# A change to a kernel

A Trainium2 kernel in raw Bass. Each change is traced through the code before it is run; then its result is given, and at the end why.

## The inputs

From the reference program:

~~~python
D_MODEL = 1024
BATCH = 1
SEQ = 512
DEPTH = 2
N_A_LAYERS = DEPTH // 2
N_B_LAYERS = DEPTH - N_A_LAYERS
GLA_HEADS = 4
GLA_DK = D_MODEL // 2 // GLA_HEADS
GLA_DV = D_MODEL // GLA_HEADS
GLA_GATE_RANK = 16
GLA_GATE_NORM = 16.0
GLA_CHUNK = 64
FOX_HEADS = 16
FOX_DH = D_MODEL // FOX_HEADS
FOX_BLOCK = 128
N_EXPERTS = 16
N_GROUPS = 4
EXPERTS_PER_GROUP = N_EXPERTS // N_GROUPS
TOP_K = 2
D_EXPERT = D_MODEL // 2
ALPHA = float((2 * DEPTH) ** 0.25)
BETA = float((8 * DEPTH) ** -0.25)
LN_EPS = 1e-5
RMS_EPS = 1e-6
kernel_name = "yoco_gla_fox_grouped_moe_deepnorm"
_drawn_inputs = setup_inputs
def setup_inputs(seed: int = 0) -> dict:
    key = jax.random.key(seed)
    ks = jax.random.split(key, 24)
    def nrm(k, shape, scale):
        return jax.random.normal(k, shape, jnp.float32) * scale
    HK = GLA_HEADS * GLA_DK
    HV = GLA_HEADS * GLA_DV
    FD = FOX_HEADS * FOX_DH
    s_in = D_MODEL ** -0.5
    x = nrm(ks[0], (BATCH, SEQ, D_MODEL), 1.0)
    gla_w_in = jnp.concatenate([
        nrm(ks[1], (N_A_LAYERS, D_MODEL, 2 * HK), s_in),
        nrm(ks[2], (N_A_LAYERS, D_MODEL, HV), s_in * BETA),
        nrm(ks[3], (N_A_LAYERS, D_MODEL, HV + GLA_GATE_RANK), s_in),
    ], axis=-1)
    gla_w_gk = nrm(ks[4], (N_A_LAYERS, GLA_GATE_RANK, HK), GLA_GATE_RANK ** -0.5)
    gla_b_gk = nrm(ks[5], (N_A_LAYERS, HK), 0.1)
    gla_norm_g = 1.0 + nrm(ks[6], (N_A_LAYERS, GLA_DV), 0.02)
    gla_w_out = nrm(ks[7], (N_A_LAYERS, HV, D_MODEL), (HV ** -0.5) * BETA)
    kv_w = jnp.concatenate([
        nrm(ks[8], (D_MODEL, FD), s_in),
        nrm(ks[9], (D_MODEL, FD), s_in * BETA),
        nrm(ks[10], (D_MODEL, FOX_HEADS), s_in),
    ], axis=-1)
    forget_bias = jax.random.uniform(ks[11], (FOX_HEADS,), jnp.float32, minval=1.0, maxval=4.0)
    fox_w_qg = nrm(ks[12], (N_B_LAYERS, D_MODEL, 2 * FD), s_in)
    fox_w_out = nrm(ks[13], (N_B_LAYERS, FD, D_MODEL), (FD ** -0.5) * BETA)
    router_w = nrm(ks[14], (D_MODEL, N_EXPERTS), s_in)
    router_bias = nrm(ks[15], (N_EXPERTS,), 0.01)
    moe_w_gate = nrm(ks[16], (DEPTH, N_EXPERTS, D_MODEL, D_EXPERT), s_in)
    moe_w_up = nrm(ks[17], (DEPTH, N_EXPERTS, D_MODEL, D_EXPERT), s_in)
    moe_w_down = nrm(ks[18], (DEPTH, N_EXPERTS, D_EXPERT, D_MODEL), (D_EXPERT ** -0.5) * BETA)
    ln_g = 1.0 + nrm(ks[19], (DEPTH, 2, D_MODEL), 0.02)
    ln_b = nrm(ks[20], (DEPTH, 2, D_MODEL), 0.02)
    return {"x": x, "gla_w_in": gla_w_in, "gla_w_gk": gla_w_gk, "gla_b_gk": gla_b_gk,
            "gla_norm_g": gla_norm_g, "gla_w_out": gla_w_out, "kv_w": kv_w,
            "forget_bias": forget_bias, "fox_w_qg": fox_w_qg, "fox_w_out": fox_w_out,
            "router_w": router_w, "router_bias": router_bias, "moe_w_gate": moe_w_gate,
            "moe_w_up": moe_w_up, "moe_w_down": moe_w_down, "ln_g": ln_g, "ln_b": ln_b}
def setup_inputs(seed=0):
    import zlib
    import numpy as np
    out = dict(_drawn_inputs(seed))
    spreads = {}
    factors = {'gla_norm_g': 2.938}
    for name, (base, spread) in spreads.items():
        noise = np.random.default_rng([zlib.crc32(name.encode()), seed]).standard_normal(out[name].shape)
        drawn = base * np.exp(spread * noise) if base else spread * noise
        out[name] = __import__('jax').numpy.asarray(drawn.astype(out[name].dtype))
    for name, factor in factors.items():
        out[name] = (out[name] * factor).astype(out[name].dtype)
    return out
~~~

## The kernel

This version passes the check below. Parts that the changes do not touch are left out, as marked.

~~~python
from contextlib import ExitStack
import concourse.bass as bass
from concourse import mybir
F32 = mybir.dt.float32
F32R = mybir.dt.float32r
BF16 = mybir.dt.bfloat16
I32 = mybir.dt.int32
U32 = mybir.dt.uint32
ALU = mybir.AluOpType
ACT = mybir.ActivationFunctionType
AX = mybir.AxisListType
P = 128
BANK = 512
class Steps:
    def __init__(self, sem):
        self.sem, self.n = sem, 0
    def mark(self, ins):
        self.n += 1
        ins.then_inc(self.sem, 1)
    def settle(self, eng):
        eng.wait_ge(self.sem, self.n)
def yoco_trunk(nc, x, gla_w_in, gla_w_gk, gla_b_gk, gla_norm_g, gla_w_out, kv_w, forget_bias, fox_w_qg,
               fox_w_out, router_w, router_bias, moe_w_gate, moe_w_up, moe_w_down, ln_g, ln_b, out):
    _, S, D = x.shape
    DEPTH, E, _, DE = moe_w_gate.shape
    RANK, HK = gla_w_gk.shape[1:]
    DV = gla_norm_g.shape[1]
    HV = gla_w_out.shape[1]
    H_A = HV // DV
    DK = HK // H_A
    H_B = forget_bias.shape[0]
    DH = fox_w_out.shape[1] // H_B
    CH = 64
    GROUPS = 4
    EPG = E // GROUPS
    T = S // P
    TABLES = 6
    K = D // P
    KE = DE // P
    CPT = P // CH
# ... lines 41 to 50 left out
    CHUNKS = 4
    GLA_PIECES = 8
    FOX_PIECES = 10
    gla0, fox0 = 0, GLA_PIECES
# ... lines 55 to 86 left out
    with ctx:
# ... lines 88 to 122 left out
        half = sb("half", [P, T * H_A])
# ... lines 124 to 132 left out
        ps = ctx.enter_context(nc.psum_tensor("ps", [P, 8, BANK], F32))
# ... lines 134 to 144 left out
        q_a, k_a, gk = at(0, H_A, S), at(2048, H_A, S), at(4096, T, HK)
        mix = at(6144, T, HV)
        e_bc, k_inv, k_end = at(10240, 2, S), at(11264, 2, S), at(12288, 2, S)
        k_tok, att, states = at(13312, T, P), at(13824, T, P), at(14336, 2 * T, DV)
        gr_in, wgk = at(16384, S)[0:RANK + 1, :], at(16896, HK)[0:RANK + 1, :]
        normg = at(17536, DV)
        narrow_raw = at(10240, 3, K * E)
        ssq = at(17792, T * H_A)
        rms = at(17808, T * H_A)
        squares = at(17824, DV)
# ... lines 155 to 188 left out
        w_free = sem("w_free")
# ... lines 190 to 196 left out
        ev_act, ev_dve = sem("ev_act"), sem("ev_dve")
# ... lines 198 to 201 left out
        kt_done, kt_ev, att_done, att_ev = sem("kt_done"), sem("kt_ev"), sem("att_done"), sem("att_ev")
        kv_done, st_done, o_done, o_ev, sq_done = (
            sem(n) for n in ("kv_done", "st_done", "o_done", "o_ev", "sq_done"))
# ... lines 205 to 220 left out
        c_copy, c_rank, c_hot, c_tbl, c_idx, c_gat, c_xt, c_xe = (
            sem("cold_" + n) for n in ("copy", "rank", "hot", "tbl", "idx", "gathered", "xt", "xt_ev"))
# ... lines 223 to 234 left out
        KV_BANKS = (4, 2)
# ... lines 236 to 238 left out
        units = []
        def plan(kind, piece, block, engine):
            units.append((kind, piece, block, engine))
        for f in range(H_A):
            plan("qa", gla0, f, "act")
        for f in range(H_A):
            plan("ka", gla0 + 1, f, "dve")
        for p in range(2):
            for t in range(T):
                plan("va", gla0 + 2 + p, (p, t), "act" if t % 2 else "dve")
        U_GLA_TAIL = len(units)
        for p in range(2):
            for t in range(T):
                plan("ga", gla0 + 4 + p, (p, t), "act")
        for t in range(T):
            for p in range(2):
                plan("oa", gla0 + 6 + p, (p, t), "dve")
        U_FOX = len(units)
# ... lines 257 to 259 left out
        U_PAIRS = len(units)
# ... lines 261 to 267 left out
        U_OUT = len(units)
# ... lines 269 to 271 left out
        def unit_of(kind, blk):
            return next(u for u, x_ in enumerate(units) if x_[0] == kind and x_[2] == blk)
# ... lines 274 to 278 left out
        def ends_piece(u):
            return all(x_[1] != units[u][1] for x_ in units[u + 1:])
# ... lines 281 to 297 left out
        def taken(u):
            e = units[u][3]
            return (ev_act if e == "act" else ev_dve), sum(1 for x_ in units[:u + 1] if x_[3] == e)
        tails = [(U_GLA_TAIL, mix, gate_a, ACT.Silu)]
# ... lines 302 to 325 left out
        def _(sp):
# ... lines 327 to 352 left out
            def experts(L):
                for n in range(HALVES):
# ... lines 355 to 358 left out
                    elif n < RAW_HALVES:
# ... lines 360 to 369 left out
            straight(gla0, [cols(w_in, c) for c in range(6)] + [cols(w_out, c) for c in range(2)])
# ... lines 371 to 380 left out
        def _(pool):
            own = Steps(pool_step)
# ... lines 383 to 387 left out
            def settle():
                pool.wait_ge(consts, n_const[0])
# ... lines 390 to 394 left out
            const(pool.memset(half[:, :], -0.5))
            const(pool.memset(att[:, :, :], 0.0))
# ... lines 397 to 402 left out
            settle()
# ... lines 404 to 414 left out
            settle()
            const(pool.affine_select(out=chunk_sums[:, CH:P], in_=chunk_sums[:, CH:P], compare_op=ALU.is_ge,
                                     fill=0.0, base=-CH, pattern=[[0, P - CH]], channel_multiplier=1))
            const(pool.affine_select(out=chunk_sums[:, P:P + CH], in_=chunk_sums[:, P:P + CH],
                                     compare_op=ALU.is_gt, fill=0.0, base=CH, pattern=[[0, CH]],
                                     channel_multiplier=-1))
            def inverse_deviation(N, t):
                pool.wait_ge(ln_stats, N * T + t + 1)
                pool.tensor_tensor(ln_r[:, t, 1:2], ln_r[:, t, 0:1], half[:, 0:1], ALU.pow).then_inc(ln_rstd, 1)
# ... lines 424 to 500 left out
            pool.wait_ge(sq_done, T * H_A)
            pool.wait_ge(rms_in, 1)
            pool.tensor_tensor(rms, ssq, half[:, 0:T * H_A], ALU.pow).then_inc(rms_out, 1)
# ... lines 504 to 524 left out
        def _(pe):
            def transpose_tile(turn, t, src):
                for kk in range(2):
                    if turn != TP_X:
                        pe.wait_ge(tp_dve, 2 * (4 * turn + t) - 1 + kk)
                    elif t == T - 1:
# ... lines 531 to 541 left out
            def unit(u, frees=0, ks=range(K)):
                kind, piece, blk, _ = units[u]
                if ks[0] == 0 and bank_before(u) is not None:
                    pe.wait_ge(*taken(bank_before(u)))
                o = ps[:, bank_of(u), :]
                _, _, lo_slot, hi_slot = mix_piece(piece)
                w_hi, w_lo = (ring_r[:, slot, :].rearrange("p (k n) -> p k n", k=K)
                              for slot in (hi_slot, lo_slot))
                first = u == 0 or all(x_[1] != piece for x_ in units[:u])
                for k in ks:
                    if first and k % (K // CHUNKS) == 0:
                        pe.wait_ge(w_low, CHUNKS * piece + k // (K // CHUNKS) + 1)
                    if kind in ("qa", "ka", "qb", "kb", "gb"):
                        f = slice(blk % 4 * P, (blk % 4 + 1) * P)
                        mm = products(o, (w_hi[:, k, f], w_lo[:, k, f]), hT_block(k, slice(0, S)), k)
                    elif kind == "ob":
                        t = blk[1]
                        if u == U_OUT:
                            pe.wait_ge(o_low, k + 1)
                        left = pair_high(k)[:, t * P:(t + 1) * P], o_lo[:, t, k * P:(k + 1) * P]
                        mm = products(o, left, (w_hi[:, k, :], w_lo[:, k, :]), k)
                    else:
                        t = blk[1]
                        mm = products(o, hT_block(k, slice(t * P, (t + 1) * P)), (w_hi[:, k, :], w_lo[:, k, :]), k)
                if ks[-1] == K - 1:
                    mm.then_inc(proj_done, 1)
                    if frees:
                        marker(frees)
            def marker(frees):
                pe.matmul(ps[:, 7, BANK - 2:BANK], ident[:, :], ident[:, 0:2], start=True, stop=True
                          ).then_inc(w_free, frees)
            def narrow(t, w):
                n = 2 * w.shape[3]
                for k in range(K):
                    for m, part in enumerate(hT_block(k, slice(t * P, (t + 1) * P))):
                        mm = pe.matmul(ps[:, 6, t * n:(t + 1) * n], part,
                                       w[:, k, :, :].rearrange("p a n -> p (a n)"),
                                       start=k == 0 and m == 0, stop=k == K - 1 and m == 1)
                return mm
# ... lines 581 to 586 stand in the diff
                        unit(u0 + T + s, frees=1 if s == T - 1 else 0)
                    if s >= 1:
                        pe.wait_ge(gated, 8 * L + T + s)
                        transpose_tile(TP_MIX[L], s - 1, src)
                for s in range(T + 2):
                    if s < T:
                        pe.wait_ge(tp_dve, 2 * (4 * TP_MIX[L] + s + 1))
                        unit(u0 + 8 + 2 * s)
                        unit(u0 + 9 + 2 * s, frees=2 if s == T - 1 else 0)
                    logits(L, s)
            def logits(L, s):
                if 1 <= s <= T:
                    pe.wait_ge(ln_ready, 2 * L * T + s)
                    transpose_tile(TP_RT[L], s - 1, Hp)
                if s >= 2:
                    pe.wait_ge(tp_dve, 2 * (4 * TP_RT[L] + s - 1))
                    mm = narrow(s - 2, rw)
                    if s == T + 1:
                        mm.then_inc(rt_logits, 1)
            def router(L):
                pe.wait_ge(rt_picked, L + 1)
                for t in range(T):
                    for s in range(t + 1):
                        before = upto_b if s == t else ones_b
                        pe.matmul(ps[:, 6, t * E:(t + 1) * E], before[:, :], picked_b[:, s, :],
                                  start=s == 0, stop=s == t)
                for s in range(T):
                    mm = pe.matmul(ps[:, 6, T * E:(T + 1) * E], ones_b[:, :], picked_b[:, s, :],
                                   start=s == 0, stop=s == T - 1)
                mm.then_inc(rt_ranks, 1)
            def experts(L):
                if L == 0:
                    for s, n in ((c_tbl, 1), (c_xt, 2), (c_gu, 1), (c_ht, 1), (c_y, 1)):
                        pe.sem_inc(s, n)
# ... lines 621 to 721 left out
                                pe.wait_ge(c_he, c + 1)
                                for b in range(2):
                                    for k in range(KE):
                                        mm = pe.matmul(ps[:, 4 + b, :], chidT[:, k * P:(k + 1) * P],
                                                       w_down[:, k, b * BANK:(b + 1) * BANK],
                                                       start=k == 0, stop=k == KE - 1)
                                mm.then_inc(c_y, 1)
                            pe.wait_ge(c_ya, before + 3)
                            pe.wait_ge(c_yd, before + 3)
                            pe.nop()
                        with pe.Else():
                            pe.nop()
                        pe.nop()
                    pe.nop()
                with pe.Else():
                    pe.nop()
                pe.nop()
            pe.wait_ge(consts, 17)
            for t in range(T):
                pe.wait_ge(x_loaded[t], 16)
                transpose_tile(TP_X, t, H)
            pe.wait_ge(par_low, 1)
            pe.wait_ge(tp_dve, 2 * T)
            for k in range(K):
                mm = products(ps[0:RANK, 6, :], (gkf[:, k, 0, :], gkf[:, k, 1, :]), hT_block(k, slice(0, S)), k)
            mm.then_inc(gr_done, 1)
            for u in range(2 * H_A):
                unit(u, frees=1 if u % H_A == H_A - 1 else 0)
                if 1 <= u <= T:
                    t = u - 1
                    if t == 0:
                        pe.wait_ge(par_loaded, 16 * 7)
                        pe.wait_ge(gr_ev, 2)
                    else:
# ... lines 756 to 763 stand in the diff
                    mm = pe.matmul(ps[:, t // 2, (t % 2) * 2 * P:(t % 2 + 1) * 2 * P],
# ... lines 765 to 780 stand in the diff
                if h:
                    pe.wait_ge(att_ev, h)
                for t in range(T):
# ... lines 784 to 816 stand in the diff
            for s in range(T + 1):
                if s < T:
                    pe.wait_ge(ln_ready, T + s + 1)
                    transpose_tile(TP_L0, s, H)
                if s >= 1:
                    pe.wait_ge(tp_dve, 2 * (4 * TP_L0 + s))
                    mm = narrow(s - 1, gkf)
                    if s == T:
                        mm.then_inc(fl_done, 1)
                    unit(U_FOX + s - 1, frees=1 if s == T else 0)
            for u in range(U_FOX + T, U_PAIRS):
                unit(u, frees=1 if u == U_PAIRS - 1 else 0)
                if u == U_FOX + T:
                    pe.wait_ge(f_ready, 1)
                    for t in range(T):
                        for s in range(t + 1):
                            mm = pe.matmul(ps[0:H_B, VALUE, t * P:(t + 1) * P], f_log[:, s * H_B:(s + 1) * H_B],
                                           upto[:, :] if s == t else one[:, :].to_broadcast([P, P]),
                                           start=s == 0, stop=s == t)
                    mm.then_inc(cum_done, 1)
            def scores(s):
                p, i = divmod(s, T)
                if i == 0:
                    pe.wait_ge(*taken(unit_of("kb", p)))
                    pe.wait_ge(*taken(unit_of("qb", p)))
                for a in range(2):
                    if s:
                        pe.wait_ge(sc_min, 2 * (s - 1) + a + 1)
                    rows = slice(a * DH, (a + 1) * DH)
                    pe.matmul(ps[:, SCORE + a, 0:(i + 1) * P], kq[rows, p % 3, 1, i * P:(i + 1) * P],
                              kq[rows, p % 3, 0, 0:(i + 1) * P], start=True, stop=True).then_inc(sc_done, 1)
            def turn(s):
                i = s % T
                for a in range(2):
                    pe.wait_ge(p_norm, 2 * s + a + 1)
# ... lines 852 to 857 left out
            def values(p):
# ... lines 859 to 863 left out
                for n in range(T):
                    for a in range(2):
                        c = p * P + a * DH
                        mm = pe.matmul(ps[a * DH:(a + 1) * DH, VALUE, n * P:S], v_b[:, n, c:c + DH],
                                       prob_t[:, a, n, n * P:S], start=n == 0, stop=n == T - 1,
                                       skip_group_check=True)
                mm.then_inc(pv_done, 1)
            unit(U_PAIRS)
            unit(U_PAIRS + 1)
            for s in (ev_act, ev_dve):
                pe.wait_ge(s, sum(1 for x_ in units[:U_PAIRS] if x_[3] == ("act" if s is ev_act else "dve")))
            for s in range(STEPS + 2):
# ... lines 876 to 879 left out
                for u, h in step_halves[s]:
                    unit(u, frees=1 if h and ends_piece(u) else 0, ks=range(4 * h, 4 * h + 4))
                if s in value_step:
                    values(value_step.index(s))
            for s in range(T + 2):
                for u in ((0, 1, 2), (3, 4), (5, 6), (7,), (), ())[s]:
                    unit(U_OUT + u, frees=2 if u == 7 else 0)
# ... lines 887 to 890 left out
        def _(act):
            own = Steps(act_step)
# ... lines 893 to 898 left out
            act.dma_start(normg, gla_norm_g.to_broadcast([P, DV])).then_inc(par_loaded, 16)
# ... lines 900 to 905 left out
            def split_narrow(m):
# ... lines 907 to 912 left out
                act.copy((gkf, rw, gkf)[m][:, :, 0, :], raw[m]).then_inc(par_high, 1)
            def split(n, chunks=range(CHUNKS)):
                L, p, lo_slot, _ = mix_piece(n)
                for q in chunks:
                    if q == 0:
                        act.wait_ge(w_loaded[lo_slot], 16 * landed[n])
                        if released_for(n, True):
                            act.wait_ge(w_free, released_for(n, True))
                    w, high, _ = split_chunk(n, q)
                    act.copy(high, w).then_inc(w_high, 1)
            def take_tile(turn, t):
                for kk in range(2):
                    act.wait_ge(tp_done, 8 * turn + 2 * t + kk + 1)
                    act.copy(hT_hi[:, 4 * kk:4 * kk + 4, t * P:(t + 1) * P],
                             ps[:, turn_bank(turn, t, kk), :].rearrange("p (k n) -> p k n", k=4)).then_inc(tp_act, 1)
            def take(u):
                kind, _, blk, engine = units[u]
                if engine != "act":
                    return
                act.wait_ge(proj_done, u + 1)
                src = ps[:, bank_of(u), :]
                if kind == "qa":
                    ins = act.copy(q_a[:, blk, :], src)
                elif kind == "va":
                    ins = act.copy(mix[:, blk[1], blk[0] * BANK:(blk[0] + 1) * BANK], src)
                elif kind == "vb":
                    ins = act.copy(v_b[:, blk[1], blk[0] * BANK:(blk[0] + 1) * BANK], src)
                elif kind == "qb":
                    if blk >= 3:
                        act.wait_ge(sc_done, 8 * (blk - 2))
                    ins = act.mul(kq[:, blk % 3, 1, :], src, -float(DH) ** -0.5)
                elif kind == "gb":
                    if blk >= 2:
                        act.wait_ge(o_gated, blk - 1)
                    ins = act.activation(gate_b[:, blk % 2, :], src, ACT.Tanh, scale=0.5)
                ins.then_inc(ev_act, 1)
            def tail(L):
                u0, _, gate, func = tails[L]
                out_piece = units[u0 + 8][1]
                def gate_unit(m):
# ... lines 953 to 956 left out
                    act.activation(gate[:, m % 2, :], ps[:, 2 + u % 4, :], func).then_inc(ev_act, 1)
                for m in range(T):
                    gate_unit(m)
                split(out_piece)
# ... lines 961 to 965 left out
                split(out_piece + 1)
# ... lines 967 to 970 left out
            def router(L):
                act.wait_ge(rt_in, L + 1)
                act.activation(rt[1], rt[0], ACT.Exp).then_inc(rt_exp, 1)
            def high_half(L, n):
# ... lines 975 to 977 left out
                elif n >= 4:
                    act.wait_ge(rt_logits, L + 1)
                elif n >= 2:
                    act.wait_ge(w_free, before_moe[L])
                w, high, _ = half_views(L, n)
                act.copy(high, w).then_inc(half_high, 1)
            def experts(L):
# ... lines 985 to 987 left out
                def take_rows(e):
                    for kk in range(2):
                        act.wait_ge(xt_done, 2 * (E * L + e) + kk + 1)
                        act.copy(xgT[:, e % 2, 0, kk * BANK:(kk + 1) * BANK], ps[:, kk, :]).then_inc(xt_high, 1)
# ... lines 992 to 1000 left out
                for e in range(E + 1):
# ... lines 1002 to 1015 left out
                    if e >= 1:
# ... lines 1017 to 1019 left out
                        for b in range(2):
                            act.copy(yb[:, (e - 1) % 2, b * BANK:(b + 1) * BANK], ps[:, 4 + b, :]).then_inc(y_ev, 1)
                    if e < E:
                        act.wait_ge(ht_done, E * L + e + 1)
                        act.copy(hidT[:, 0, :], ps[:, 6, :]).then_inc(ht_high, 1)
                act.wait_ge(counted, L + 1)
                most = act.value_load(counts[0:1, E:E + 1], min_val=0, max_val=S)
                with act.If(most > P):
                    with act.Fori(0, E) as e:
                        n_rows = act.value_load(counts[0:1, bass.ds(e, 1)], min_val=0, max_val=S)
                        with act.If(n_rows > P):
# ... lines 1031 to 1035 left out
                            with act.Fori(0, 3) as m:
                                c = before + m
                                for kk in range(2):
                                    act.wait_ge(c_xt, c * 2 + kk + 1)
                                    act.copy(cxgT[:, kk * BANK:(kk + 1) * BANK], ps[:, kk, :]).then_inc(c_xe, 1)
# ... lines 1041 to 1044 left out
                                act.wait_ge(c_sca, c * 16)
                                act.copy(cyb[:, 0:BANK], ps[:, 4, :]).then_inc(c_ya, 1)
                            act.nop()
                        with act.Else():
                            act.nop()
                        act.nop()
                    act.nop()
                with act.Else():
                    act.nop()
                act.nop()
            z_t = states.rearrange("p a b -> p (a b)").rearrange("p (t n) -> p t n", t=T)
            def take_logits(t):
                act.wait_ge(z_min, t + 1)
                act.activation(z_t[:, t, :], ps[:, 6, :], ACT.Abs).then_inc(z_abs, 1)
            take_tile(TP_X, 0)
            take_tile(TP_X, 1)
            split_narrow(0)
            take_tile(TP_X, 2)
            take_tile(TP_X, 3)
            split(gla0)
            split(gla0 + 1)
            split_narrow(1)
            for u in range(H_A):
                take(u)
                if u >= 1:
                    take_logits(u - 1)
            split_narrow(2)
            take_logits(T - 1)
            split(gla0 + 2)
            for t in range(T):
                act.wait_ge(z_abs, t + 1)
                own.mark(act.activation(z_t[:, t, :], z_t[:, t, :], ACT.Exp, scale=-1.0))
            for t in range(T):
                own.settle(act)
                act.activation(z_t[:, t, :], z_t[:, t, :], ACT.Ln, bias=1.0).then_inc(z_ln, 1)
# ... lines 1080 to 1110 stand in the diff
            split(fox0)
            split(fox0 + 1)
            for t in range(T):
                take_tile(TP_L0, t)
            act.wait_ge(fl_z, 1)
            own.mark(act.activation(f_tmp, f_tmp, ACT.Abs))
            own.settle(act)
            own.mark(act.activation(f_tmp, f_tmp, ACT.Exp, scale=-1.0))
            own.settle(act)
            act.activation(f_tmp, f_tmp, ACT.Ln, bias=1.0).then_inc(fl_ln, 1)
            for p in range(2):
                for t in range(T):
                    take(U_FOX + T * p + t)
                if p == 1:
                    act.wait_ge(cum_done, 1)
                    act.copy(cumT[0:H_B, :], ps[0:H_B, VALUE, :]).then_inc(cum_ev, 1)
                split(fox0 + 2 + p)
            def part_high(p):
                act.wait_ge(o_gated, p + 1)
                if HI_FREE[p]:
                    act.wait_ge(sc_done, 2 * HI_FREE[p])
                act.copy(pair_high(p).rearrange("p (t n) -> p t n", t=T), pair_tokens(v_b, p)).then_inc(o_high, 1)
            take(U_PAIRS)
            take(U_PAIRS + 1)
            for s in range(STEPS + 3):
                for u in ended[s - 1] if s else ():
                    take(u)
                if s - 1 in value_step:
                    p = value_step.index(s - 1)
                    act.wait_ge(pv_done, p + 1)
                    act.mul(pair_tokens(v_b, p), ps[:, VALUE, :].rearrange("p (t n) -> p t n", t=T), 0.5
                            ).then_inc(pv_ev, 1)
                if 2 <= s <= STEPS + 1:
                    r = s - 2
                    p, i = divmod(r, T)
                    if p and i == 0:
                        act.wait_ge(pv_done, p)
                    for a in range(2):
                        act.wait_ge(pt_done, 2 * r + a + 1)
                        act.copy(prob_t[:, a, 0:i + 1, i * P:(i + 1) * P],
                                 ps[:, TURNED + a, 0:(i + 1) * P].rearrange("p (n k) -> p n k", n=i + 1)
                                 ).then_inc(pt_ev, 1)
                if s < STEPS:
                    w = (s % T + 1) * P
                    for a in range(2):
                        g = 2 * s + a
                        act.wait_ge(sc_min, g + 1)
                        act.activation(prob[:, s % 3, a, 0:w], prob[:, s % 3, a, 0:w], ACT.Exp, scale=-1.0,
# ... lines 1159 to 1162 left out
                for n, q in split_step.get(s, ()):
                    split(fox0 + 2 + n, range(q, q + 1))
            part_high(6)
            part_high(7)
            split(fox0 + 9)
# ... lines 1168 to 1174 left out
        def _(dve):
            own = Steps(dve_step)
            def do(ins):
                own.mark(ins)
                own.settle(dve)
# ... lines 1180 to 1184 left out
            def split(n, chunks=range(CHUNKS)):
                for q in chunks:
                    dve.wait_ge(w_high, CHUNKS * n + q + 1)
                    w, high, low = split_chunk(n, q)
                    dve.tensor_tensor(low, w, high.bitcast(F32), ALU.subtract).then_inc(w_low, 1)
# ... lines 1190 to 1200 left out
            def take(u):
                kind, _, blk, engine = units[u]
                if engine != "dve":
                    return
                dve.wait_ge(proj_done, u + 1)
                src = ps[:, bank_of(u), :]
                if kind == "ka":
                    ins = dve.tensor_copy(k_a[:, blk, :], src)
                elif kind == "va":
                    ins = dve.tensor_copy(mix[:, blk[1], blk[0] * BANK:(blk[0] + 1) * BANK], src)
                elif kind == "vb":
                    ins = dve.tensor_copy(v_b[:, blk[1], blk[0] * BANK:(blk[0] + 1) * BANK], src)
                elif kind == "kb":
                    if blk >= 3:
                        dve.wait_ge(sc_done, 8 * (blk - 2))
                    ins = dve.tensor_copy(kq[:, blk % 3, 0, :], src)
                ins.then_inc(ev_dve, 1)
            def statistics(N, t):
                for p in range(2):
                    own.mark(dve.bn_stats(ln_bn[:, t, p, :], H[:, t, p * BANK:(p + 1) * BANK]))
                own.settle(dve)
# ... lines 1222 to 1236 left out
            def tail(L):
                u0, src, gate, _ = tails[L]
                out_piece = units[u0 + 8][1]
                def gate_heads(m):
                    p, t = units[u0 + m][2]
                    dve.wait_ge(*taken(u0 + m))
# ... lines 1243 to 1246 left out
                split(out_piece)
# ... lines 1248 to 1252 left out
                split(out_piece + 1)
                def add(t):
                    for p in range(2):
# ... lines 1256 to 1258 left out
                        dve.scalar_tensor_tensor(out=hp, in0=hp, scalar=ALPHA, in1=ps[:, 2 + u % 4, :],
                                                 op0=ALU.mult, op1=ALU.add).then_inc(ev_dve, 1)
                    dve.wait_ge(*taken(u0 + 8 + 2 * t + 1))
# ... lines 1262 to 1271 left out
            def router(L):
# ... lines 1273 to 1292 left out
                own.mark(dve.tensor_tensor(big, pair[:, :, :, 0], pair[:, :, :, 1], ALU.max))
                do(dve.tensor_tensor(small, pair[:, :, :, 0], pair[:, :, :, 1], ALU.min))
                flat = [v.rearrange("p t g -> p (t g)") for v in rs]
                own.mark(dve.tensor_tensor(flat[0], big[:, :, 0], big[:, :, 1], ALU.max))
                own.mark(dve.tensor_tensor(flat[1], big[:, :, 0], big[:, :, 1], ALU.min))
# ... lines 1298 to 1324 left out
                own.mark(dve.tensor_copy(info[:, :, 0:E, 0], over_e(row_id[:, :])))
                own.mark(dve.tensor_copy(info[:, :, 0:E, 1], over_e(row_id[:, :])))
# ... lines 1327 to 1332 left out
                own.mark(dve.tensor_copy(total[:, :], ps[0:1, 6, T * E:(T + 1) * E]))
                dve.tensor_copy(rv[7], rv[6]).then_inc(rt_ready, 1)
                dve.wait_ge(rt_ready, L + 1)
            def count_parts(L):
                own.mark(dve.tensor_copy(counts[:, 0:E], total[:, :]))
                own.mark(dve.tensor_reduce(counts[:, E:E + 1], total[:, :], AX.X, ALU.max))
# ... lines 1339 to 1356 left out
            def experts(L):
# ... lines 1358 to 1456 left out
                if L == 0:
                    split(fox0)
                    split(fox0 + 1)
# ... lines 1460 to 1465 left out
                        scale(N, s)
                    if s >= 1 and L == 0:
                        take_tile(TP_L0, s - 1)
            dve.wait_ge(consts, 17)
            own.mark(dve.tensor_copy(upto_b[:, :], upto[:, :]))
            own.mark(dve.tensor_copy(ones_b[:, :], one[:, :].to_broadcast([P, P])))
            dve.memset(gr_in, 1.0).then_inc(gr_ev, 1)
            z_t = states.rearrange("p a b -> p (a b)").rearrange("p (t n) -> p t n", t=T)
            def take_logits(t):
                dve.wait_ge(z_done, t + 1)
                dve.tensor_scalar(gk[:, t, :], ps[:, 6, :], 0.0, None, ALU.min).then_inc(z_min, 1)
            take_tile(TP_X, 0)
            take_tile(TP_X, 1)
            split_narrow(0)
            take_tile(TP_X, 2)
            take_tile(TP_X, 3)
            split(gla0)
            dve.wait_ge(gr_done, 1)
            dve.wait_ge(gr_ev, 1)
            dve.tensor_copy(gr_in[0:RANK, :], ps[0:RANK, 6, :]).then_inc(gr_ev, 1)
            split(gla0 + 1)
            split_narrow(1)
            for t in range(T - 1):
                take_logits(t)
            take(H_A)
            take_logits(T - 1)
            split_narrow(2)
            split(gla0 + 2)
            for u in range(H_A + 1, 2 * H_A):
                take(u)
            split(gla0 + 3)
            for t in range(T):
                dve.wait_ge(z_ln, t + 1)
                dve.tensor_tensor(gk[:, t, :], gk[:, t, :], z_t[:, t, :], ALU.subtract).then_inc(gk_ready, 1)
# ... lines 1500 to 1507 stand in the diff
                dve.scalar_tensor_tensor(out=q_a[:, h, :], in0=q_a[:, h, :], scalar=float(DK) ** -0.5,
                                         in1=e_bc[:, b, :], op0=ALU.mult, op1=ALU.mult).then_inc(decayed, 1)
                for v in (k_inv, k_end):
                    dve.tensor_tensor(v[:, b, :], v[:, b, :], k_a[:, h, :], ALU.mult).then_inc(decayed, 1)
            dve.wait_ge(*taken(H_A - 1))
            dve.wait_ge(*taken(2 * H_A - 1))
# ... lines 1514 to 1519 stand in the diff
                dve.tensor_copy(k_tok.rearrange("p t n -> p (t n)"), ps[:, 2, :]).then_inc(kt_ev, 1)
                dve.wait_ge(att_done, h + 1)
                mask = chunk_sums[:, 0:P].bitcast(U32).unsqueeze(1).to_broadcast([P, T, P])
                dve.copy_predicated(att, mask, ps[:, 3, :].rearrange("p (t n) -> p t n", t=T)).then_inc(att_ev, 1)
                for n in range(2 * T - 1):
                    t, c = divmod(n, CPT)
                    if c == 0:
                        dve.wait_ge(kv_done, 4 * h + t + 1)
                    kv = ps[:, KV_BANKS[t % 2] + c, 0:DV]
                    if n == 0:
                        dve.tensor_copy(states[:, 1, :], kv).then_inc(st_done, 1)
                    else:
                        dve.wait_ge(st_done, 7 * h + n)
                        last = n * CH + CH - 1
                        dve.scalar_tensor_tensor(out=states[:, n + 1, :], in0=states[:, n, :],
                                                 scalar=e_bc[:, b, last:last + 1], in1=kv,
                                                 op0=ALU.mult, op1=ALU.add).then_inc(st_done, 1)
# ... lines 1537 to 1545 stand in the diff
            for t in range(T):
                for h in range(H_A):
                    v = mix[:, t, h * DV:(h + 1) * DV]
                    own.mark(dve.scalar_tensor_tensor(out=v, in0=v, scalar=rms[:, t * H_A + h:t * H_A + h + 1],
                                                      in1=normg, op0=ALU.mult, op1=ALU.mult))
            own.settle(dve)
            dve.tensor_copy(ssq, rms).then_inc(normed, 1)
            dve.wait_ge(normed, 1)
            tail(0)
            router(0)
            experts(0)
            dve.wait_ge(fl_done, 1)
            f3 = f_tmp.rearrange("p (t h) -> p t h", t=T)
            halves = ps[:, 6, 0:2 * T * H_B].rearrange("p (t a h) -> p t a h", t=T, a=2)
            do(dve.tensor_tensor(f3, halves[:, :, 1, :], fbias[:, :].unsqueeze(1).to_broadcast([P, T, H_B]), ALU.add))
            do(dve.tensor_tensor(f3, halves[:, :, 0, :], f3, ALU.add))
            dve.tensor_scalar(f_log, f_tmp, 0.0, None, ALU.min).then_inc(fl_z, 1)
            dve.wait_ge(fl_ln, 1)
            dve.tensor_tensor(f_log, f_log, f_tmp, ALU.subtract).then_inc(f_ready, 1)
            for p in range(2):
                for t in range(T):
                    take(U_FOX + T * p + t)
                split(fox0 + 2 + p)
            def part_low(p):
                dve.wait_ge(o_high, p + 1)
                dve.tensor_tensor(pair_tokens(o_lo, p), pair_tokens(v_b, p),
                                  pair_high(p).bitcast(F32).rearrange("p (t n) -> p t n", t=T),
                                  ALU.subtract).then_inc(o_low, 1)
            def gate_pair(p):
                dve.wait_ge(*taken(unit_of("gb", p)))
                dve.wait_ge(pv_ev, p + 1)
                v = pair_tokens(v_b, p)
                dve.scalar_tensor_tensor(out=v, in0=gate_b[:, p % 2, :].rearrange("p (t n) -> p t n", t=T), scalar=1.0,
                                         in1=v, op0=ALU.add, op1=ALU.mult).then_inc(o_gated, 1)
            take(U_PAIRS)
            take(U_PAIRS + 1)
            for s in range(STEPS + 3):
                for u in ended[s - 1] if s else ():
                    take(u)
# ... lines 1585 to 1614 left out
                for n, q in split_step.get(s, ()):
                    split(fox0 + 2 + n, range(q, q + 1))
# ... lines 1617 to 1621 left out
            split(fox0 + 9)
            for s in range(T + 1):
                for m in ((0, 1, 2), (3, 4), (5, 6), (7,), ())[s]:
# ... lines 1625 to 1628 left out
                    dve.scalar_tensor_tensor(out=hp, in0=hp, scalar=ALPHA, in1=ps[:, bank_of(u), :],
                                             op0=ALU.mult, op1=ALU.add).then_inc(ev_dve, 1)
                if s < T:
                    dve.wait_ge(*taken(unit_of("ob", (1, s))))
# ... lines 1633 to 1642 left out
    T = ranks.shape[1]
# ... lines 1644 to 1666 left out
~~~

## The check

Each version is built for the chip and then run in the instruction-level simulator with its race detector on. The run must end, and the outputs must be finite and agree with the reference within bounds. A version can fail by a data race, a semaphore race, a deadlock, NaN or inf, wrong values, a read of memory that it has not written, or a refusal by the build. The simulator fills memory that was never written with NaN and refuses most reads of bytes that still belong to an earlier tile. The race detector takes semaphore waits and drains, with what follows from them, as order. Queue order serves between TensorE's matmuls and transposes, except in the row-tile case below; on another engine it does not order a compute instruction's write after an earlier compute instruction's read, whatever the distance. It also counts as data races, when nothing orders them, two engines on one PSUM bank and 32-partition quadrant, reads included; two matmuls from different row tiles of one tiling mode into one bank and quadrant; and two Pool instructions in which different Q7 cores both read or both write the same 16 partitions, the cores being counted from each operand's start partition. A wait on an engine's compute instruction covers its earlier compute instructions. Most reads of SBUF or PSUM bytes last written under another tensor's name are refused, padding included.

## Change 1, to the kernel above

~~~diff
--- before.py
+++ after.py
@@ -581,6 +581,8 @@
             def tail(L):
                 u0, src, _, _ = tails[L]
                 for s in range(T):
+                    if s == T - 1:
+                        pe.wait_ge(o_ev, 4 * H_A)
                     unit(u0 + s, frees=1 if s == T - 1 else 0)
                 for s in range(T + 1):
                     if s < T:
@@ -756,8 +758,6 @@
                         pe.wait_ge(z_abs, t)
                     pe.matmul(ps[:, 6, :], gr_in[:, t * P:(t + 1) * P], wgk, start=True, stop=True
                               ).then_inc(z_done, 1)
-            for u in range(2 * H_A, U_GLA_TAIL):
-                unit(u, frees=1 if u % T == T - 1 else 0)
             def decay_sums(h):
                 pe.wait_ge(gk_ready, T) if h == 0 else pe.wait_ge(bc_exp, 6 * h)
                 for t in range(T):
@@ -765,16 +765,49 @@
                                    gk[:, t, h * DK:(h + 1) * DK], chunk_sums[:, :], start=True, stop=True)
                     if t % 2:
                         mm.then_inc(bc_done, 1)
-            for s in (ev_act, ev_dve):
-                pe.wait_ge(s, sum(1 for x_ in units[:U_GLA_TAIL] if x_[3] == ("act" if s is ev_act else "dve")))
-            decay_sums(0)
+            def chunk_states(h, t):
+                if t == 0:
+                    if h == 0:
+                        pe.wait_ge(*taken(U_GLA_TAIL - 2))
+                        pe.wait_ge(*taken(U_GLA_TAIL - 1))
+                    else:
+                        pe.wait_ge(st_done, 7 * h - 1)
+                    pe.wait_ge(kt_ev, h + 1)
+                elif t == 1:
+                    pe.wait_ge(att_ev, h + 1)
+                else:
+                    pe.wait_ge(st_done, 7 * h + 2 * t - 2)
+                for c in range(CPT if t < T - 1 else 1):
+                    mm = pe.matmul(ps[:, KV_BANKS[t % 2] + c, 0:DV],
+                                   k_tok[c * CH:(c + 1) * CH, t, :],
+                                   mix[c * CH:(c + 1) * CH, t, h * DV:(h + 1) * DV], start=True, stop=True)
+                mm.then_inc(kv_done, 1)
+            def head_output(h, t):
+                if 4 * h + t >= 2:
+                    pe.wait_ge(o_ev, 4 * h + t - 1)
+                pe.wait_ge(att_ev, h + 1)
+                pe.wait_ge(st_done, 7 * h + 2 * t + 1)
+                mm = pe.matmul(ps[:, 6 + t % 2, 0:DV], att[:, t, :], mix[:, t, h * DV:(h + 1) * DV], start=True,
+                               stop=False, skip_group_check=True)
+                for c in range(CPT):
+                    n = CPT * t + c
+                    if n:
+                        mm = pe.matmul(ps[c * CH:(c + 1) * CH, 6 + t % 2, 0:DV],
+                                       q_a[:, h, n * CH:(n + 1) * CH], states[:, n, :],
+                                       start=False, stop=True, skip_group_check=True)
+                mm.then_inc(o_done, 1)
+            for u in range(2 * H_A, U_GLA_TAIL):
+                if u == U_GLA_TAIL - 2:
+                    decay_sums(0)
+                unit(u, frees=1 if u % T == T - 1 else 0)
             for h in range(H_A):
                 b = h % 2
-                if h + 1 < H_A:
-                    decay_sums(h + 1)
                 pe.wait_ge(decayed, 3 * (h + 1))
                 if h:
                     pe.wait_ge(kt_ev, h)
+                else:
+                    pe.wait_ge(*taken(U_GLA_TAIL - 4))
+                    pe.wait_ge(*taken(U_GLA_TAIL - 3))
                 for t in range(T):
                     mm = pe.transpose(ps[:, 2, t * P:(t + 1) * P], k_end[:, b, t * P:(t + 1) * P], ident[:, :])
                 mm.then_inc(kt_done, 1)
@@ -784,33 +817,13 @@
                     mm = pe.matmul(ps[:, 3, t * P:(t + 1) * P], k_inv[:, b, t * P:(t + 1) * P],
                                    q_a[:, h, t * P:(t + 1) * P], start=True, stop=True)
                 mm.then_inc(att_done, 1)
-                pe.wait_ge(kt_ev, h + 1)
-                for t in range(T):
-                    if t == 1:
-                        pe.wait_ge(att_ev, h + 1)
-                    elif 2 * h + t >= 2:
-                        pe.wait_ge(st_done, 7 * h + 2 * t - 2 if t else 7 * h - 1)
-                    for c in range(CPT if t < T - 1 else 1):
-                        mm = pe.matmul(ps[:, KV_BANKS[t % 2] + c, 0:DV],
-                                       k_tok[c * CH:(c + 1) * CH, t, :],
-                                       mix[c * CH:(c + 1) * CH, t, h * DV:(h + 1) * DV], start=True, stop=True)
-                    mm.then_inc(kv_done, 1)
-                pe.wait_ge(att_ev, h + 1)
-                for t in range(T):
-                    if 4 * h + t >= 2:
-                        pe.wait_ge(o_ev, 4 * h + t - 1)
-                    pe.wait_ge(st_done, 7 * h + 2 * t + 1)
-                    bank = ps[:, 6 + t % 2, 0:DV]
-                    mm = pe.matmul(bank, att[:, t, :], mix[:, t, h * DV:(h + 1) * DV], start=True, stop=False,
-                                   skip_group_check=True)
-                    for c in range(CPT):
-                        n = CPT * t + c
-                        if n:
-                            mm = pe.matmul(ps[c * CH:(c + 1) * CH, 6 + t % 2, 0:DV],
-                                           q_a[:, h, n * CH:(n + 1) * CH], states[:, n, :],
-                                           start=False, stop=True, skip_group_check=True)
-                    mm.then_inc(o_done, 1)
-            pe.wait_ge(o_ev, 4 * H_A)
+                if h + 1 < H_A:
+                    decay_sums(h + 1)
+                chunk_states(h, 0)
+                for t in range(1, T):
+                    chunk_states(h, t)
+                    head_output(h, t - 1)
+                head_output(h, T - 1)
             tail(0)
             router(0)
             experts(0)
@@ -1080,31 +1093,35 @@
             split(gla0 + 3)
             for u in range(2 * H_A, 2 * H_A + T):
                 take(u)
+            own.mark(act.activation(squares[:, 0:1], half[:, 0:1], ACT.Exp))
             split(gla0 + 4)
-            for u in range(2 * H_A + T, U_GLA_TAIL):
-                take(u)
             def exps(h):
                 b = h % 2
                 for m in range(2):
                     act.wait_ge(bc_done, 2 * h + m + 1)
                     if h >= 2 and m == 0:
-                        act.wait_ge(o_ev, 4 * (h - 1))
+                        act.wait_ge(o_done, 4 * (h - 1))
                     src = ps[:, m, :].rearrange("p (t c n) -> p t c n", t=2, c=2)
                     cols = slice(m * 2 * P, (m + 1) * 2 * P)
                     for dst, part, sign in ((e_bc, 0, 1.0), (k_inv, 0, -1.0), (k_end, 1, 1.0)):
                         act.activation(dst[:, b, cols].rearrange("p (t n) -> p t n", t=2), src[:, :, part, :],
                                        ACT.Exp, scale=sign).then_inc(bc_exp, 1)
+            take(U_GLA_TAIL - 3)
             exps(0)
+            take(U_GLA_TAIL - 1)
+            own.settle(act)
             for h in range(H_A):
                 if h + 1 < H_A:
                     exps(h + 1)
-                split(gla0 + 5, range(h, h + 1))
                 for t in range(T):
+                    act.wait_ge(o_done, 4 * h + t + 1)
+                    act.copy(mix[:, t, h * DV:(h + 1) * DV], ps[:, 6 + t % 2, 0:DV]).then_inc(o_ev, 1)
                     act.wait_ge(o_ev, 4 * h + t + 1)
                     if 4 * h + t:
                         act.wait_ge(sq_done, 4 * h + t)
                     act.activation(squares, mix[:, t, h * DV:(h + 1) * DV], ACT.Square,
                                    accum_out=ssq[:, t * H_A + h:t * H_A + h + 1]).then_inc(sq_done, 1)
+                split(gla0 + 5, range(h, h + 1))
             tail(0)
             router(0)
             experts(0)
@@ -1500,8 +1517,7 @@
             for u in range(2 * H_A, 2 * H_A + T):
                 take(u)
             split(gla0 + 4)
-            for u in range(2 * H_A + T, U_GLA_TAIL):
-                take(u)
+            take(U_GLA_TAIL - 4)
             def decay(h):
                 b = h % 2
                 dve.wait_ge(bc_exp, 6 * (h + 1))
@@ -1514,6 +1530,7 @@
             dve.wait_ge(consts, 17)
             dve.wait_ge(par_loaded, 16 * 7)
             decay(0)
+            take(U_GLA_TAIL - 2)
             for h in range(H_A):
                 b = h % 2
                 dve.wait_ge(kt_done, h + 1)
@@ -1537,9 +1554,6 @@
                 if h + 1 < H_A:
                     decay(h + 1)
                 split(gla0 + 5, range(h, h + 1))
-                for t in range(T):
-                    dve.wait_ge(o_done, 4 * h + t + 1)
-                    dve.tensor_copy(mix[:, t, h * DV:(h + 1) * DV], ps[:, 6 + t % 2, 0:DV]).then_inc(o_ev, 1)
             dve.wait_ge(sq_done, T * H_A)
             dve.tensor_scalar(ssq, ssq, 1.0 / DV, RMS_EPS, ALU.mult, ALU.add).then_inc(rms_in, 1)
             dve.wait_ge(rms_out, 1)
~~~

### Trace

1. The hunks, in order.
 - PE `tail`: adds `wait_ge(o_ev, 4 * H_A)` before its fourth unit.
 - PE: the va unit loop moves, and the full `ev_act`/`ev_dve` wait goes. `decay_sums(0)` (banks 0, 1) now comes before unit U_GLA_TAIL-2. New `chunk_states` (banks 2 to 5) and `head_output` (banks 6, 7).
 - PE head loop: `decay_sums(h + 1)` comes after the attention products; state and output products interleave; the final `o_ev` wait goes.
 - ACT: a one-column Exp into `squares`; units 13 and 15 are taken around `exps(0)`; `exps` waits on `o_done`; ACT copies the outputs into `mix`; the split comes last.
 - DVE: takes unit 12 before `decay(0)` and unit 14 after it; its output copies go.

2. Units: qa is 0..3, ka 4..7, va 8..15, so U_GLA_TAIL is 16. In the second va half, 12 and 14 go to DVE, 13 and 15 to ACT. `bank_of` is left out; the tail's own code reads `ps[:, 2 + u % 4, :]`, which for the same rule gives units 12..15 banks 2, 3, 4, 5. DVE takes 4..7, 8, 10, 12, 14 and ACT takes 0..3, 9, 11, 13, 15, so the `taken` counts still follow issue order.

3. Without the full wait, is any bank overwritten early in head 0? Transposes to bank 2 and products to bank 3 follow `taken(U_GLA_TAIL - 4)` and `taken(U_GLA_TAIL - 3)`, units 12 and 13. `chunk_states(0, 0)` writes banks 4 and 5 after `taken` of 14 and 15. Those last counts also cover every write of values to `mix`. Banks 2, 3, 4, 5 are matched one to one.

4. Banks 0 and 1 for `decay_sums(0)`: it waits `gk_ready` = 4. DVE signals that after `z_ln` = 4 from ACT, and both engines finished their x tiles earlier. That also orders the narrow raw reads at 10240 before `exps(0)` writes `e_bc` there. Bank 6's logit reads on both engines lie behind the same chain, before the first head output.

5. Start-up cycle? PE issues units 12 and 13, then needs `gk_ready`. DVE gives it before taking 8 to 11, and ACT's Ln precedes its split of piece 3. ACT then takes 13 and runs `exps(0)` on `bc_done` 1 and 2. PE meanwhile issues units 14 and 15, whose previous bank users are 10 and 11. DVE takes 12, waits `bc_exp` 6, decays, takes 14. ACT takes 15. Every wait points to something already issuable; the marker at unit 15 needs neither `exps` nor `decay`.

6. `chunk_states` counts. For h=0: t=1 waits `att_ev` 1, t=2 waits `st_done` 2, t=3 waits 4. Reads n=0,1 free banks 4,5; n=2,3 free banks 2,3. For h=1, t=0 waits 6, which is n=5 of head 0, the last read of bank 5. For h=3, t=0 waits 20 = 14+6. `att_ev` follows the `k_tok` copy on DVE, so it frees both 2 and 3. The two row tiles of one trip go to separate banks.

7. `head_output`: t=0 waits `st_done` 7h+1, t=1 7h+3, t=2 7h+5, t=3 7h+7. For t=2 the n=4 state needs `chunk_states(h, 2)`, issued one trip earlier; for t=3 n=6 needs `chunk_states(h, 3)`, also earlier. The state indices 2t and 2t+1 are written by then, and index 0 is skipped. Bank 6 or 7 reuse waits `o_ev` 4h+t-1, the copy two outputs back: h=0,t=2 gives 1; h=3,t=3 gives 14.

8. DVE no longer waits on `o_done`. May it overwrite `states` or `att` while PE still reads them? In head 1 `states[:, 1, :]` is written after `kv_done` 5, whose matmul is issued after `head_output(0, 3)`. `att` is written after `att_done` 2, also later in PE order. The Trainium skill's TensorE page says matmuls start and complete in program order, so those counts cover the old reads. `k_tok` is rewritten after `kt_done` 2, likewise. The next bank 2 transposes follow `st_done` 7h+7, which includes n=6.

9. `exps(h)` for h=2 waits `o_done` 4 instead of `o_ev` 4. Readers of half 0 of `e_bc`, `k_inv`, `k_end`: PE transposes and products of head 0, DVE's decay (behind `decayed`) and DVE's `scalar=e_bc[...]` reads. `head_output(0, 3)` waited `st_done` 7, past all scalar reads. For h=3, `o_done` 8 does the same. Banks 0 and 1: `decay_sums(2)` waits `bc_exp` 12, after `exps(1)` read them.

10. Steady-state cycle? In head h ACT first needs `bc_done` of h+1, which PE issues before any state product; that needs `bc_exp` 6(h+1), from ACT's previous trip. ACT then copies four outputs, then splits chunk h. DVE finishes seven state steps, does `decay(h + 1)`, then waits `w_high` for the chunk. PE's last output needs only state 7h+7 and an earlier copy, so ACT reaches the split and DVE resumes. At h=3 no `decay` or `exps` remains and the same order completes. The piece 5 release condition is left out, but every va marker is issued before head 0.

11. ACT copies. `act.copy(mix..., ps[:, 6 + t % 2, 0:DV])` reads PSUM and writes SBUF, legal for ScalarE. `o_done` 4h+t+1 covers both the state and output reads of that `mix` slice. ACT waits `o_ev` on itself before Square, and `sq_done` before reusing `squares`. DVE normalizes after `sq_done` 16.

12. The one-column Exp: `half` is set by Pool under `consts`; PE waits `consts` 17 before the first transposes ACT follows through `tp_done`. The memset of `half` is the first constant printed. Exp(-0.5) is finite. Its write to `squares` (17824, after `rms` ends at 17824) is settled by `own.settle(act)` before the first Square.

13. Removing PE's final `o_ev` wait: units 16..18 write banks 2, 3, 4. DVE's last reads there are behind `st_done` 28, awaited by `head_output(3, 3)`, and `att_ev` 4. Unit 19's marker writes bank 7, which ACT may be reading; the added wait for 16 comes just before it, ahead of later transposes too. ACT overwrites its gate buffer only after `proj_done` of these units, so behind all heads.

14. The riskiest new access is DVE writing the next head's `states` without an `o_done` wait; `dve.wait_ge(kv_done, 4 * h + t + 1)` closes it. No printed line leaves an unordered access or a cycle; arithmetic is unchanged. The remaining risk lies in unprinted `bank_of`, `bank_before` and release counts. The version should pass.

Verdict before the run: it passes the check (chance of passing: 88 in 100).

### Result

The version passed the check. It also gave the right result on a Trainium2 chip.

## Why change 1 passed

A near version failed with a data race:

~~~text
PsumBankConflict: PSUM bank conflict (core 0): PE WRITE(ps) and the earlier Activation READ(ps) both use PSUM bank 7, partitions 0-31, and nothing orders them: the earlier instruction is Activation instruction #118 and engine PE is only synchronized with Activation instructions through #114.
Prior Instruction I-7941 : ACT TensorCopy wait:S[o_done]>=16 out=[dt.float32@arena_set+9984:[[18624, 128], [1, 256]]] in=[dt.float32@ps_set+3584:[[4096, 128], [1, 256]]]  update:S[o_ev]++1
[cut]
~~~

From that version to this one:

~~~diff
--- before.py
+++ after.py
@@ -582,4 +582,6 @@
                 u0, src, _, _ = tails[L]
                 for s in range(T):
+                    if s == T - 1:
+                        pe.wait_ge(o_ev, 4 * H_A)
                     unit(u0 + s, frees=1 if s == T - 1 else 0)
                 for s in range(T + 1):
~~~

The weak place is the move of the output copies from DVE to ACT together with the loss of `pe.wait_ge(o_ev, 4 * H_A)` before `tail(0)`. PE's last head output, `head_output(3, 3)`, waits only for `o_ev` 14 (4·3+3−1), so PE leaves the heads without knowing that copies 15 and 16 are done. Copy 16 reads `ps[:, 6 + t % 2, 0:DV]`, bank 7.

In `tail`, unit `u0 + 3` has `frees=1`, and its `marker` writes `ps[:, 7, BANK - 2:BANK]`. The columns differ, but the check counts a PSUM bank and 32-partition quadrant, and the Trainium skill (PSUM) says that two engines there at once collide, disjoint columns included. The new `pe.wait_ge(o_ev, 4 * H_A)` stands just before that unit, so the marker follows all 16 copies.

The near version differs only by that wait. Its message names the ACT copy with `wait:S[o_done]>=16` as #118, while PE is synchronized through #114. With a copy and a Square per output, #114 is copy 14, which fits the `o_ev` 14 wait. The message does not name the PE instruction; the marker is the likely one. Units 16 to 18 go to banks 2, 3 and 4, so they need no such wait.

The trace in hindsight. Step 13 decided it: it found the marker's write to bank 7, ACT's possible read there and the added wait for 16 before it. Step 7's 14 for h=3, t=3 is the count behind the near version's #114. Step 14 ranks another access as riskiest, the rewrite of `states`; that one is closed as steps 8 and 14 say, but the near run broke at step 13's place. Steps 2, 3, 5 and 13 rest on `bank_of` or `bank_before`, step 10 on the left-out release counts, and step 13 on left-out lines of ACT's gate. The pass settles those doubts for the check; the separate chip run gave the right result.

To carry over. When PSUM evacuation moves to another engine and the final wait on it is dropped or moved, find the next TensorE write to each evacuated bank, tiny marker matmuls included, and check that a wait for the last evacuation stands before it.
